# A change to a kernel

A Trainium2 kernel in raw Bass. Each change is traced through the code before it is run; then its result is given, and at the end why.

## The inputs

From the reference program:

~~~python
D_MODEL = 1024
BATCH = 1
SEQ = 2048
DEPTH = 1
HEAD_DIM = 64
W_A = D_MODEL // 4
W_B = D_MODEL // 2
W_C = D_MODEL // 4
NH_A = W_A // HEAD_DIM
NH_B = W_B // HEAD_DIM
NG_C = 4
G_C = W_C // NG_C
N_HEADS_TOTAL = NH_A + NH_B + W_C // HEAD_DIM
MIX_WIDTH = W_A + W_B + W_C
IN_COLS = 2 * W_A + 3 * W_B + W_C
CHUNK = 128
SB_BLOCK = 128
POOL_WINDOWS = (2, 4, 8, 16)
D_FF = ((8 * D_MODEL // 3) + 127) // 128 * 128
CONV_WIDTH = 3
EPS = 1e-6
kernel_name = "hybrid_sgu_stickbreak_pool_convffn"
_drawn_inputs = setup_inputs
def setup_inputs(seed: int = 0) -> dict:
    key = jax.random.key(seed)
    ks = jax.random.split(key, 16)
    f32 = jnp.float32
    def nrm(k, shape, scale):
        return jax.random.normal(k, shape, f32) * scale
    return {
        "x": nrm(ks[0], (BATCH, SEQ, D_MODEL), 1.0),
        "norm1_g": 1.0 + nrm(ks[1], (DEPTH, D_MODEL), 0.05),
        "w_in": nrm(ks[2], (DEPTH, D_MODEL, IN_COLS), D_MODEL ** -0.5),
        "sgu_norm_g": 1.0 + nrm(ks[3], (DEPTH, W_A), 0.05),
        "sgu_w": nrm(ks[4], (DEPTH, NH_A, CHUNK, CHUNK), 0.05),
        "sgu_b": 1.0 + nrm(ks[5], (DEPTH, NH_A, CHUNK), 0.05),
        "pool_w": nrm(ks[6], (DEPTH, NG_C, G_C, G_C), G_C ** -0.5),
        "pool_scale": 1.0 + nrm(ks[7], (DEPTH, W_C), 0.05),
        "mix_norm_g": 1.0 + nrm(ks[8], (DEPTH, MIX_WIDTH), 0.05),
        "w_o": nrm(ks[9], (DEPTH, MIX_WIDTH, D_MODEL), MIX_WIDTH ** -0.5),
        "norm2_g": 1.0 + nrm(ks[10], (DEPTH, D_MODEL), 0.05),
        "w_up": nrm(ks[11], (DEPTH, D_MODEL, 2 * D_FF), D_MODEL ** -0.5),
        "conv_w": nrm(ks[12], (DEPTH, CONV_WIDTH, 2 * D_FF), CONV_WIDTH ** -0.5),
        "conv_b": nrm(ks[13], (DEPTH, 2 * D_FF), 0.01),
        "w_down": nrm(ks[14], (DEPTH, D_FF, D_MODEL), D_FF ** -0.5),
        "final_g": 1.0 + nrm(ks[15], (D_MODEL,), 0.05),
    }
def setup_inputs(seed=0):
    import zlib
    import numpy as np
    out = dict(_drawn_inputs(seed))
    spreads = {}
    factors = {'sgu_norm_g': 8.0, 'sgu_b': 7.794, 'pool_scale': 3.039, 'conv_b': 8.0}
    for name, (base, spread) in spreads.items():
        noise = np.random.default_rng([zlib.crc32(name.encode()), seed]).standard_normal(out[name].shape)
        drawn = base * np.exp(spread * noise) if base else spread * noise
        out[name] = __import__('jax').numpy.asarray(drawn.astype(out[name].dtype))
    for name, factor in factors.items():
        out[name] = (out[name] * factor).astype(out[name].dtype)
    return out
~~~

## The kernel

This version passes the check below. Parts that the changes do not touch are left out, as marked.

~~~python
from contextlib import ExitStack
import concourse.bass as bass
from concourse import mybir
F32 = mybir.dt.float32
F32R = mybir.dt.float32r
ACT = mybir.ActivationFunctionType
ALU = mybir.AluOpType
AX_X = mybir.AxisListType.X
P = 128
S, D = 2048, 1024
KD = D // P
HD, NHB = 64, 8
NHT = 16
NB = S // P
TW = 512
NT = S // TW
BPT = TW // P
DFF = 2816
NF = DFF // P
EPS = 1e-6
FIRST_PIECES = 2
BIG = 1e30
QSCALE = HD ** -0.5
CHUNK_ORDER = [4, 8, 5, 9, 0, 6, 10, 1, 7, 11, 2, 3, 12, 13]
def attention_slots():
    return [(T, c, i, (i + 1) * P if c == T else TW) for T in range(NT) for c in range(T, -1, -1) for i in range(BPT)]
def split_products(pe, out, parts, first=True, last=True):
    n = len(parts)
    for i, (sh, sl, mh, ml) in enumerate(parts):
        pe.matmul(out, sh, mh, start=first and i == 0, stop=False)
        pe.matmul(out, sh, ml, start=False, stop=False)
        mm = pe.matmul(out, sl, mh, start=False, stop=last and i == n - 1)
    return mm
def project_norm(nc, io, mem):
    hT_hi, hT_lo, ident = mem["hT_hi"], mem["hT_lo"], mem["ident"]
    q_chunk, k_chunk = 0, 1
    with ExitStack() as ctx:
        def sb(name, shape, dt=F32):
            return ctx.enter_context(nc.sbuf_tensor("pn_" + name, shape, dt))
# ... lines 40 to 49 left out
        wv_hi = sb("wv_hi", [P, KD, 512], F32R)
        wv_lo = sb("wv_lo", [P, KD, 512], F32R)
        wc_raw = sb("wc_raw", [P, KD, P])
        wc_hi = sb("wc_hi", [P, KD, P], F32R)
        wc_lo = sb("wc_lo", [P, KD, P], F32R)
        chunk_hi, chunk_lo = ([own[:], old[:, 0:2].rearrange("p a (b c) -> p (a b) c", c=P)]
                              for own, old in ((wc_hi, wv_hi), (wc_lo, wv_lo)))
        staged = sb("staged", [P, 2, 2 * TW])
        v_out = [staged[:, n].rearrange("s (h a e) -> s h a e", h=NHB, a=2) for n in range(2)]
        qk_out = [staged[:, n].rearrange("c (a t) -> c a t", a=2) for n in range(2)]
        turned = [ctx.enter_context(nc.psum_tensor(f"pn_turned{i}", [P, TW], F32)) for i in range(4)]
# ... lines 61 to 69 left out
        turned_done, turned_high, turned_split = sem("turned_done"), sem("turned_high"), sem("turned_split")
# ... lines 71 to 75 left out
        def _(sp):
# ... lines 77 to 82 left out
            for k in range(KD):
# ... lines 84 to 90 left out
            sp.dma_start(wc_raw[:], io["w_chunks"][q_chunk]).then_inc(wc_loaded, 16)
            for b in range(NB):
# ... lines 93 to 95 left out
                sp.dma_start(io["v_hbm"][:, b // BPT, :, b % BPT, :].rearrange("h s e -> s h e"),
                             staged[:, b % 2].rearrange("s (h a) -> s h a", h=NHB)).then_inc(stored[b % 2], 16)
                if b == 1:
                    sp.wait_ge(wc_split, 1)
                    sp.dma_start(wc_raw[:], io["w_chunks"][k_chunk]).then_inc(wc_loaded, 16)
            for n in range(NQK):
                dst = io["q_hbm"] if n < NT else io["k_hbm"]
                cols = slice(n % NT * TW, (n % NT + 1) * TW)
                sp.wait_ge(prod_split, NB + n + 1)
                sp.dma_start(dst[:, 0:P, cols].rearrange("a c t -> c a t"),
                             staged[:, n % 2].rearrange("c (a t) -> c a t", a=2)).then_inc(stored[n % 2], 16)
            for slot in range(2):
                sp.wait_ge(stored[slot], 16 * (NB + NQK) // 2)
        @block.gpsimd
        def _(pool):
            pool.memset(ident[:], 0.0).then_inc(ident_zero, 1)
            pool.wait_ge(ident_zero, 1)
            pool.affine_select(out=ident[:], in_=ident[:], compare_op=ALU.not_equal, fill=1.0, base=0,
# ... lines 114 to 119 left out
            for k in range(KD):
# ... lines 121 to 125 left out
                pool.tensor_tensor(wv_lo[:, k], wv_raw[:, k % 2], wv_hi[:, k].bitcast(F32), ALU.subtract).then_inc(wv_split, 1)
            def split_chunk(n):
# ... lines 128 to 130 left out
                pool.tensor_tensor(chunk_lo[n], wc_raw[:], chunk_hi[n].bitcast(F32), ALU.subtract).then_inc(wc_split, 1)
# ... lines 132 to 138 left out
        def _(act):
            for b in range(NB + 2):
                if b < NB:
                    act.wait_ge(x_loaded[b % 2], 16 * (b // 2 + 1))
                    if b >= 2:
                        act.wait_ge(turned_done, 2 * (b - 1))
                    act.activation(xn[:, b % 2], x_in[:, b % 2], ACT.Square, accum_out=sumsq[:, b:b + 1]).then_inc(sumsq_done, 1)
                if 1 <= b <= NB:
                    for n in (2 * (b - 1), 2 * (b - 1) + 1):
                        act.wait_ge(turned_done, n + 1)
                        dst = hT_hi[:, 4 * (n % 2):4 * (n % 2) + 4, (b - 1) * P:b * P]
                        act.activation(dst, turned[n % 4][:].rearrange("p (k t) -> p k t", k=4), ACT.Copy).then_inc(turned_high, 1)
                if b >= 2:
# ... lines 152 to 155 left out
                    act.activation(v_out[n % 2][:, :, 0, :].bitcast(F32R), prod[n % 2][:].rearrange("p (h e) -> p h e", h=NHB),
                                   ACT.Copy).then_inc(prod_high, 1)
            for n in range(NQK):
                act.wait_ge(prod_done, NB + n + 1)
                act.wait_ge(stored[n % 2], 16 * ((NB + n) // 2))
                act.activation(qk_out[n % 2][:, 0].bitcast(F32R), prod[n % 2][:], ACT.Copy,
                               scale=QSCALE if n < NT else 1.0).then_inc(prod_high, 1)
        @block.vector
        def _(dve):
            dve.wait_ge(gain_loaded, 16)
            for b in range(NB + 2):
                if b < NB:
                    dve.wait_ge(sumsq_done, b + 1)
                    dve.tensor_scalar(meansq[:, b:b + 1], sumsq[:, b:b + 1], 1.0 / D, EPS, ALU.mult, ALU.add).then_inc(meansq_done, 1)
                    dve.wait_ge(rstd_done, b + 1)
                    dve.scalar_tensor_tensor(out=xn[:, b % 2], in0=x_in[:, b % 2], scalar=rstd[:, b:b + 1], in1=gain[:],
                                             op0=ALU.mult, op1=ALU.mult).then_inc(xn_done, 1)
                if 1 <= b <= NB:
                    for n in (2 * (b - 1), 2 * (b - 1) + 1):
                        dve.wait_ge(turned_high, n + 1)
                        ks = slice(4 * (n % 2), 4 * (n % 2) + 4)
                        dve.tensor_tensor(hT_lo[:, ks, (b - 1) * P:b * P], turned[n % 4][:].rearrange("p (k t) -> p k t", k=4),
                                          hT_hi[:, ks, (b - 1) * P:b * P].bitcast(F32), ALU.subtract).then_inc(turned_split, 1)
                if b >= 2:
                    n = b - 2
                    dve.wait_ge(prod_high, n + 1)
                    dve.tensor_tensor(v_out[n % 2][:, :, 1, :].bitcast(F32R), prod[n % 2][:].rearrange("p (h e) -> p h e", h=NHB),
                                      v_out[n % 2][:, :, 0, :], ALU.subtract).then_inc(prod_split, 1)
            for n in range(NQK):
                dve.wait_ge(prod_high, NB + n + 1)
                dve.scalar_tensor_tensor(out=qk_out[n % 2][:, 1].bitcast(F32R), in0=prod[n % 2][:], scalar=QSCALE if n < NT else 1.0,
                                         in1=qk_out[n % 2][:, 0], op0=ALU.mult, op1=ALU.subtract).then_inc(prod_split, 1)
        @block.tensor
        def _(pe):
            pe.wait_ge(ident_ready, 1)
            def turn(b):
                pe.wait_ge(xn_done, b + 1)
                for n in (2 * b, 2 * b + 1):
                    if n >= 4:
                        pe.wait_ge(turned_split, n - 3)
                    for j in range(4):
                        k = 4 * (n % 2) + j
                        mm = pe.transpose(turned[n % 4][:, j * P:(j + 1) * P], xn[:, b % 2, k * P:(k + 1) * P], ident[:])
                    mm.then_inc(turned_done, 1)
            turn(0)
            turn(1)
            for b in range(NB):
                if b == 0:
                    pe.wait_ge(wv_split, KD)
                pe.wait_ge(turned_split, 2 * b + 2)
                if b >= 2:
                    pe.wait_ge(prod_split, b - 1)
                ts = slice(b * P, (b + 1) * P)
                split_products(pe, prod[b % 2][:], [(hT_hi[:, k, ts], hT_lo[:, k, ts], wv_hi[:, k], wv_lo[:, k])
                                                    for k in range(KD)]).then_inc(prod_done, 1)
                if b + 2 < NB:
                    turn(b + 2)
            for n in range(NQK):
                T = n % NT
                pe.wait_ge(wc_split, n // NT + 1)
                pe.wait_ge(prod_split, NB + n - 1)
                ts = slice(T * TW, (T + 1) * TW)
                split_products(pe, prod[n % 2][:], [(chunk_hi[n // NT][:, k], chunk_lo[n // NT][:, k], hT_hi[:, k, ts],
                                                     hT_lo[:, k, ts]) for k in range(KD)]).then_inc(prod_done, 1)
def attend(nc, io, mem):
    hT_hi, hT_lo, ident = mem["hT_hi"], mem["hT_lo"], mem["ident"]
# ... lines 222 to 235 stand in the diff
    def ends_tile(s):
        _, c, i, _ = HEAD[s % PER_HEAD]
        return c == 0 and i == BPT - 1
    def tile_number(s):
        return sum(ends_tile(r) for r in range(s))
    with ExitStack() as ctx:
        def sb(name, shape, dt=F32):
            return ctx.enter_context(nc.sbuf_tensor("at_" + name, shape, dt))
        def sem(name):
            return ctx.enter_context(nc.semaphore("at_" + name))
# ... lines 246 to 252 stand in the diff
        q_t = sb("q_t", [P, 2, 2, TW], F32R)
        k_t = sb("k_t", [P, 2, TW], F32R)
# ... lines 255 to 268 stand in the diff
        scan_done, weight_done, carry_done = sem("scan_done"), sem("weight_done"), sem("carry_done")
        turned_done, turned_high, turned_split = sem("turned_done"), sem("turned_high"), sem("turned_split")
        av_done, y_copied, y_stored = sem("av_done"), sem("y_copied"), sem("y_stored")
        w_loaded, w_high, w_split = sem("w_loaded"), sem("w_high"), sem("w_split")
        fill_done, fill_high, fill_split, fill_stored = sem("fill_done"), sem("fill_high"), sem("fill_split"), sem("fill_stored")
        def pairs(engine, body):
            body(0)
            with engine.Fori(1, 3) as p:
                body(p)
            body(3)
        def has(p, s):
            return s < PER_PAIR and not (isinstance(p, int) and p == 0 and s < 0)
        def last(p):
            return isinstance(p, int) and p == 3
        block = ctx.enter_context(nc.Block())
        @block.sync
        def _(sp):
            def load_q(p, e, T):
                slot = T % 2
                for a in (1, 0):
                    for half in range(2):
                        sp.dma_start(q_t[half * HD:(half + 1) * HD, slot, a].bitcast(F32),
                                     io["q_hbm"][a, bass.ds(p * P + e * HD, HD), T * TW:(T + 1) * TW]).then_inc(q_loaded[slot], 16)
            def load_k(p, g):
                T, c, _, _ = HEAD[BPT * g % PER_HEAD]
                e = g // GROUPS
                for half in (1, 0):
                    sp.dma_start(k_t[half * HD:(half + 1) * HD, g % 2].bitcast(F32),
                                 io["k_hbm"][half, bass.ds(p * P + e * HD, HD), c * TW:(c + 1) * TW]).then_inc(k_loaded[g % 2], 16)
            def load_v(p, g):
                T, c, _, _ = HEAD[BPT * g % PER_HEAD]
                sp.dma_start(v_t[:, g % 2].bitcast(F32).rearrange("s j e -> s (j e)"),
                             io["v_hbm"][bass.ds(2 * p + g // GROUPS, 1), c].rearrange("h s j e -> s (h j e)")).then_inc(v_loaded[g % 2], 16)
            def store_y(p, s):
                e, T = s % PER_PAIR // PER_HEAD, HEAD[s % PER_HEAD][0]
                head = 2 * p + e if s >= 0 else 2 * p - 1
                sp.wait_ge(y_copied, p * 8 + tile_number(s) + 1 if s >= 0 else p * 8)
                sp.dma_start(io["o_hbm"][bass.ds(head, 1), :, T * TW:(T + 1) * TW].rearrange("h e t -> (h e) t"), y_out[:]).then_inc(y_stored, 16)
            def store_fill(p, f):
                sp.wait_ge(fill_split, p * NFILL + f + 1)
                cols = slice(f % NT * TW, (f % NT + 1) * TW)
                if last(p) or f // NT == 2:
                    row = p + (f // NT if last(p) else 0)
                    sp.dma_start(io["ap_hbm"][bass.ds(row, 1), :, cols].rearrange("n c t -> (n c) t"), staged[:, 0]).then_inc(fill_stored, 16)
                else:
                    dst = io["q_hbm"] if f // NT == 0 else io["k_hbm"]
                    sp.dma_start(dst[:, bass.ds(p * P + P, P), cols].rearrange("a c t -> c a t"), staged[:]).then_inc(fill_stored, 16)
            def pair(p):
                for g in range(2 * GROUPS):
                    s = BPT * g
                    T = HEAD[s % PER_HEAD][0]
                    if is_diag(s) and not (last(p) and s // PER_HEAD == 1 and T == NT - 1):
                        e, T1 = (s // PER_HEAD, T + 1) if T < NT - 1 else (s // PER_HEAD + 1, 0)
                        if has(p, s - 1):
                            sp.wait_ge(scores_done, p * PER_PAIR + s)
                        if e == 2:
                            sp.wait_ge(fill_stored, p * (NFILL * 16) + 8 * 16)
                        load_q(p, e, T1)
                    if not (last(p) and g == 2 * GROUPS - 1):
# ... lines 328 to 347 stand in the diff
            sp.dma_start(w_raw[:], io["w_chunks"][2]).then_inc(w_loaded, 16)
            pairs(sp, pair)
            store_y(3, PER_PAIR - 1)
            sp.wait_ge(y_stored, 16 * NHB * NT)
            sp.wait_ge(fill_stored, 16 * 4 * NFILL)
        @block.gpsimd
        def _(pool):
            pool.memset(y_out[:, 0:P], 0.0).then_inc(mask_zero, 1)
            pool.wait_ge(mask_zero, 1)
            pool.affine_select(out=y_out[:, 0:P], in_=y_out[:, 0:P], compare_op=ALU.is_gt, fill=-BIG, base=0,
                               pattern=[[-1, P]], channel_multiplier=1).then_inc(mask_set, 1)
            def pair(p):
                for s in range(PER_PAIR):
                    _, _, i, w = HEAD[s % PER_HEAD]
# ... lines 362 to 368 stand in the diff
        @block.scalar
        def _(act):
            def pair(p):
                for s in range(PER_PAIR + (TURN_LAG if last(p) else 0)):
                    if s < PER_PAIR:
                        _, _, i, w = HEAD[s % PER_HEAD]
                        at = p * PER_PAIR + s
# ... lines 376 to 391 stand in the diff
                        n0 = r % BPT * P if is_diag(r) else 0
                        at = p * PER_PAIR + r
                        act.wait_ge(turned_done, at + 1)
                        if has(p, r - 2):
                            act.wait_ge(av_done, at - 1)
                        act.activation(att_hi[:, r % 2, n0:TW], turned[r % 2][:, n0:TW], ACT.Copy).then_inc(turned_high, 1)
# ... lines 398 to 411 stand in the diff
                        dve.wait_ge(keep_done, at + 1)
                        if has(p, s - 2):
                            dve.wait_ge(carry_done, at - 1)
                        if is_diag(s):
                            dve.memset(product[:, s % 2, w:w + 1], 1.0)
                            n = w
                        else:
                            n = w + 1
# ... lines 420 to 426 stand in the diff
                        if not (isinstance(p, int) and p == 0 and tiles == 0):
                            dve.wait_ge(y_stored, (p * 8 + tiles) * 16)
                        dve.tensor_copy(y_out[:], y_acc[:]).then_inc(y_copied, 1)
                    for f in range(NFILL):
# ... lines 431 to 442 stand in the diff
                        dve.wait_ge(turned_high, p * PER_PAIR + r + 1)
# ... lines 444 to 463 stand in the diff
            def scores(p, s):
                T, _, i, w = HEAD[s % PER_HEAD]
                g = s // BPT
                if i == 0:
                    pe.wait_ge(k_loaded[g % 2], 32 * (p * GROUPS + g // 2 + 1))
# ... lines 469 to 481 stand in the diff
                if j == 0:
                    pe.wait_ge(weight_done, p * PER_PAIR + r + BPT)
                if has(p, r - 2):
# ... lines 485 to 491 stand in the diff
                n0 = j * P if is_diag(r) else 0
                pe.wait_ge(turned_split, p * PER_PAIR + r + 1)
                if j == 0:
                    pe.wait_ge(v_loaded[g % 2], 16 * (p * GROUPS + g // 2 + 1))
                starts = is_diag(r) and j == 0
                if starts:
                    tiles = tile_number(r)
                    if not (isinstance(p, int) and p == 0 and tiles == 0):
                        pe.wait_ge(y_copied, p * 8 + tiles)
                v = v_t[:, g % 2, j]
                pe.matmul(y_acc[:, n0:TW], v, att_hi[:, r % 2, n0:TW], start=starts, stop=False)
                pe.matmul(y_acc[:, n0:TW], v, att_lo[:, r % 2, n0:TW], start=False,
                          stop=ends_tile(r % PER_PAIR)).then_inc(av_done, 1)
            def project(p, s):
                for f in range(NFILL):
                    part = s - FILL_START[f]
                    if not 0 <= part < FILL_STEPS:
                        continue
                    w, T = f // NT, f % NT
# ... lines 511 to 524 stand in the diff
                for s in range(PER_PAIR + (AV_LAG if last(p) else 0)):
                    if s < PER_PAIR:
                        scores(p, s)
                    if has(p, s - TURN_LAG):
                        turn(p, s - TURN_LAG)
                    if has(p, s - AV_LAG):
                        multiply_v(p, s - AV_LAG)
                    if s < PER_PAIR:
                        project(p, s)
            pe.wait_ge(mask_ready, 1)
            pairs(pe, pair)
HALO = 16
POOL_WINDOWS = (2, 4, 8, 16)
def mix(nc, io, mem):
    ident = mem["ident"]
    with ExitStack() as ctx:
        def sb(name, shape, dt=F32):
            return ctx.enter_context(nc.sbuf_tensor("mx_" + name, shape, dt))
        def sem(name):
            return ctx.enter_context(nc.semaphore("mx_" + name))
        def sem2(name):
            return [sem(name + "0"), sem(name + "1")]
        wo_raw = mem["wo_raw"]
        wo_hi, wo_lo = sb("wo_hi", [P, KD, D], F32R), sb("wo_lo", [P, KD, D], F32R)
# ... lines 549 to 553 left out
        yT_hi, yT_lo = sb("yT_hi", [P, 2, KD, P], F32R), sb("yT_lo", [P, 2, KD, P], F32R)
        xn = sb("xn", [P, D])
        h_out = sb("h_out", [P, 2, 2, KD, P])
# ... lines 557 to 569 left out
        gelu_turned, y_b, small = (ctx.enter_context(nc.psum_tensor("mx_" + n, [P, TW], F32)) for n in ("gelu_turned", "y_b", "small"))
        turned = ctx.enter_context(nc.psum_tensor("mx_turned", [P, 2, TW], F32))
# ... lines 572 to 585 left out
        def pipeline(engine, slot, start, end):
            for b in range(start, 4):
                slot(b // 2, b % 2)
            with engine.Fori(2, 6) as i:
                slot(i, 0)
                slot(i, 1)
            for b in range(12, end + 1):
                slot(b // 2, b % 2)
# ... lines 594 to 600 left out
        WO_SHARE = {(-2, 1): range(0, 3), (-1, 0): range(3, 6), (-1, 1): range(6, KD)}
        block = ctx.enter_context(nc.Block())
        @block.sync
        def _(sp):
            def tokens(k):
                return bass.ds(k * P, P)
# ... lines 607 to 609 left out
            def load_p(k, q):
                if early(k):
                    src, dst = io["ap_hbm"][4:6, :, 0:P], p_t[:, q, :, HALO:HALO + P]
                else:
                    src, dst = io["ap_hbm"][4:6, :, bass.ds(k * P - HALO, HALO + P)], p_t[:, q]
# ... lines 615 to 617 left out
            def load_for_ffn_up():
                for half in range(2):
                    sp.dma_start(mem["w_raw"][:, half], io["w_up"][0, half].rearrange("c k m -> c (k m)")).then_inc(mem["w_loaded"][half], 16)
                for q in range(2):
                    sp.wait_ge(h_stored[q], 32 * BPT // 2)
                for piece in range(FIRST_PIECES):
                    ks = slice(piece * KD // FIRST_PIECES, (piece + 1) * KD // FIRST_PIECES)
                    for a in range(2):
                        sp.dma_start(mem["first_tile"][:, a, ks].bitcast(F32), io["h2_hbm"][a, ks, :, 0:TW].rearrange("k c t -> c k t")).then_inc(mem["first_loaded"][piece], 16)
            def slot(i, parity):
# ... lines 628 to 663 left out
            for g in range(4):
                rows = slice(g % 2 * HD, g % 2 * HD + HD)
# ... lines 666 to 670 left out
            pipeline(sp, slot, -3, NB + 1)
# ... lines 672 to 675 left out
        def _(pool):
# ... lines 677 to 682 left out
            def add_windows(k, h, q):
                tok, p = p_t[:, q], HALO + P
                lo, hi = slice(0, HD), slice(HD, P)
# ... lines 686 to 706 left out
            def slot(i, parity):
# ... lines 708 to 717 left out
                if at:
                    inverse_root(y_stat, ymean_done, ystd_done, at[0])
                    pool.wait_ge(yn_done, at[0] + 1)
                    pool.tensor_tensor(y_t[:, at[2]], y_t[:, at[2]], mix_g[:], ALU.mult).then_inc(yg_done, 1)
            pool.wait_ge(halo_zero, 2)
            pipeline(pool, slot, -3, NB + 1)
        @block.scalar
        def _(act):
            def slot(i, parity):
# ... lines 727 to 731 left out
                if at:
                    k, h, q = at
                    for n in range(2):
# ... lines 735 to 737 left out
                        act.activation(h_out[:, q, 0, 4 * n:4 * n + 4].bitcast(F32R),
                                       turned[:, n].rearrange("p (k t) -> p k t", k=4), ACT.Copy).then_inc(hT_high, 1)
                at = stage(i, parity, 2)
                if at:
# ... lines 742 to 745 left out
                    act.activation(y_t[:, q, 256:768], y_b[:], ACT.Copy).then_inc(yb_copied, 1)
# ... lines 747 to 759 left out
                if at:
                    k, h, q = at
                    for n in range(2):
# ... lines 763 to 765 left out
                        act.activation(yT_hi[:, q, 4 * n:4 * n + 4], turned[:, n].rearrange("p (k t) -> p k t", k=4),
                                       ACT.Copy).then_inc(yT_high, 1)
# ... lines 768 to 771 left out
                if isinstance(i, int) and (i, parity) in WO_SHARE:
                    for k in WO_SHARE[i, parity]:
                        act.wait_ge(wo_loaded[k // 4], 16)
                        act.activation(wo_hi[:, k], wo_raw[:, k], ACT.Copy).then_inc(wo_high, 1)
            pipeline(act, slot, -3, NB + 1)
        @block.vector
        def _(dve):
            dve.tensor_copy(two_ident[0:HD], ident[0:HD, 0:HD]).then_inc(const_ready, 1)
            dve.tensor_copy(two_ident[HD:P], ident[HD:P, HD:P]).then_inc(const_ready, 1)
            dve.wait_ge(const_loaded, 16 * N_CONST)
            def mean_plus_eps(stat, n, done):
                dve.tensor_scalar(stat[:, 1], stat[:, 0], 1.0 / n, EPS, ALU.mult, ALU.add).then_inc(done, 1)
# ... lines 784 to 787 left out
            def add_residual(k, h, q, n):
                cols = slice(n * TW, (n + 1) * TW)
# ... lines 790 to 792 left out
                dve.tensor_tensor(x_t[:, q, cols], proj[:, n], x_t[:, q, cols], ALU.add).then_inc(x2_done, 1)
            def slot(i, parity):
# ... lines 795 to 798 left out
                if at:
                    k, h, q = at
                    for n in range(2):
                        dve.wait_ge(hT_high, k * 2 + n + 1)
                        dve.tensor_tensor(h_out[:, q, 1, 4 * n:4 * n + 4].bitcast(F32R), turned[:, n].rearrange("p (k t) -> p k t", k=4),
                                          h_out[:, q, 0, 4 * n:4 * n + 4], ALU.subtract).then_inc(hT_split, 1)
                if heads:
# ... lines 806 to 811 left out
                    dve.tensor_tensor(mean[:], window[:], (inv_first if early(k) else inv_rest)[:], ALU.mult).then_inc(mean_done, 1)
# ... lines 813 to 815 left out
                    dve.tensor_tensor(pooled[:], mean[:], p_t[:, q, :, HALO:HALO + P], ALU.subtract).then_inc(pooled_done, 1)
                    dve.wait_ge(vstd_done, k + 1)
                    dve.tensor_tensor(per_head(v_n[:], 4), per_head(gelu_turned[:, 256:512], 4), spread(v_stat[:, 2], 4), ALU.mult).then_inc(vn_done, 1)
# ... lines 819 to 821 left out
                if heads:
                    dve.wait_ge(vn_done, k + 1)
                    dve.tensor_tensor(v_g[:], v_n[:], sgu_g[:], ALU.mult).then_inc(vg_done, 1)
                if second_norm:
                    k, h, q = second_norm
                    dve.wait_ge(xstd_done, k + 1)
                    dve.scalar_tensor_tensor(out=xn[:], in0=x_t[:, q], scalar=x_stat[:, 2], in1=norm2_g[:],
                                             op0=ALU.mult, op1=ALU.mult).then_inc(xn_done, 1)
# ... lines 830 to 859 left out
        def _(pe):
            def project(k, q, n):
# ... lines 862 to 867 left out
                cols = slice(n * TW, (n + 1) * TW)
                split_products(pe, proj[:, n], [(yT_hi[:, q, c], yT_lo[:, q, c], wo_hi[:, c, cols], wo_lo[:, c, cols])
                                                for c in range(KD)]).then_inc(proj_done, 1)
            def turn(src, done):
                for n in range(2):
                    for j in range(4):
                        c = 4 * n + j
                        mm = pe.transpose(turned[:, n, j * P:(j + 1) * P], src[:, c * P:(c + 1) * P], ident[:])
                    mm.then_inc(done, 1)
            def slot(i, parity):
# ... lines 878 to 888 left out
                if at:
# ... lines 890 to 896 left out
                    for j in range(2):
                        mm = pe.matmul(small[:, 256 + j * P:256 + (j + 1) * P], pooled[:, j], pool_w[:, j], start=True, stop=True)
# ... lines 899 to 903 left out
                if at:
# ... lines 905 to 908 left out
                    for j in range(4):
                        mm = pe.transpose(gelu_turned[:, j * P:(j + 1) * P], a_t[:, q, j], ident[:])
# ... lines 911 to 914 left out
                    for j in range(NHB):
                        mm = pe.matmul(y_b[:, j * HD:(j + 1) * HD], o_t[:, q, j], two_ident[:], start=True, stop=True)
# ... lines 917 to 928 left out
def ffn_up(nc, io, mem):
    with ExitStack() as ctx:
        def sb(name, shape, dt=F32):
            return ctx.enter_context(nc.sbuf_tensor("up_" + name, shape, dt))
# ... lines 933 to 936 left out
        w_raw = mem["w_raw"][:].rearrange("c n (k m) -> c n k m", k=KD)
        w_hi, w_lo = sb("w_hi", [P, 2, KD, P], F32R), sb("w_lo", [P, 2, KD, P], F32R)
# ... lines 939 to 944 left out
        w_loaded, first_loaded, gated_stored = mem["w_loaded"], mem["first_loaded"], mem["gated_stored"]
        w_high, w_split = sem("w_high"), sem("w_split")
# ... lines 947 to 949 left out
        LAST = NF - 1
        def tile_cols(T, back=0):
# ... lines 952 to 954 left out
        def _(sp):
# ... lines 956 to 978 left out
        def _(pool):
            def split(c, half):
                pool.wait_ge(w_high, c * 2 + half + 1)
                pool.tensor_tensor(w_lo[:, half], w_raw[:, half], w_hi[:, half].bitcast(F32), ALU.subtract).then_inc(w_split, 1)
            def gate(c):
# ... lines 984 to 1003 left out
        def _(act):
# ... lines 1005 to 1009 left out
            def last_tap(c, half):
# ... lines 1011 to 1013 left out
                act.activation(z_c[:, half], z[half][:], ACT.Identity, bias=per_channel(c, half, 3),
                               scale=per_channel(c, half, 2)).then_inc(tap2_done, 1)
# ... lines 1016 to 1031 left out
            for half in range(2):
                for T in range(NT):
                    act.wait_ge(z_done[half], LAST * NT + T + 1)
                    act.activation(z_c[:, half, tile_cols(T)], z[half][:, tile_cols(T)], ACT.Identity, bias=per_channel(LAST, half, 3),
                                   scale=per_channel(LAST, half, 2)).then_inc(tap2_done, 1)
# ... lines 1037 to 1040 left out
        def _(dve):
            def taps(c, half, n, cols):
                for tap, done, ready in ((1, tap1_done, tap2_done), (0, conv_done, tap1_done)):
                    back = 2 - tap
# ... lines 1045 to 1057 left out
        def _(pe):
            def product(half, T):
                cols = slice(T * TW, (T + 1) * TW)
# ... lines 1061 to 1082 left out
def ffn_down(nc, io, mem):
    with ExitStack() as ctx:
        def sb(name, shape, dt=F32):
            return ctx.enter_context(nc.sbuf_tensor("dn_" + name, shape, dt))
# ... lines 1087 to 1090 left out
        w_first, w_rest = mem["w_raw"], sb("w_rest", [P, NF - 2, D])
        w_hi, w_lo = sb("w_hi", [P, 2, D], F32R), sb("w_lo", [P, 2, D], F32R)
# ... lines 1093 to 1099 left out
        acc = [ctx.enter_context(nc.psum_tensor(f"dn_acc{j}", [P, D], F32)) for j in range(BPT)]
        w_loaded, g_loaded, gated_stored = mem["down_loaded"], mem["g_loaded"], mem["gated_stored"]
# ... lines 1102 to 1106 left out
        HEAD = 4
# ... lines 1108 to 1124 left out
        def _(sp):
# ... lines 1126 to 1150 left out
        def _(pool):
# ... lines 1152 to 1169 left out
        def _(act):
# ... lines 1171 to 1195 left out
        def _(dve):
# ... lines 1197 to 1227 left out
        def _(pe):
            def step(T, n, q, start, stop):
                pe.wait_ge(split_done, n * 2 + 2)
                for j in range(BPT):
# ... lines 1232 to 1234 left out
                    for half in range(2):
                        cols = slice(half * TW, (half + 1) * TW)
                        mm = split_products(pe, acc[j][:, cols], [(g_hi[:, q, t], g_lo[:, q, t], w_hi[:, q, cols], w_lo[:, q, cols])],
# ... lines 1238 to 1253 left out
def build(nc, io, upto=5):
    def hbm(name, shape):
        io[name] = nc.dram_tensor(name, shape, F32, kind="Internal").ap()
# ... lines 1257 to 1264 left out
    with ExitStack() as ctx:
        mem = {"ident": ctx.enter_context(nc.sbuf_tensor("ident", [P, P], F32))}
        with ExitStack() as front:
            for n in ("hT_hi", "hT_lo"):
                mem[n] = front.enter_context(nc.sbuf_tensor(n, [P, KD, S], F32R))
# ... lines 1270 to 1274 left out
        with nc.sbuf_tensor("wo_raw", [P, KD, D], F32) as mem["wo_raw"]:
            pass
        for n, shape, dt in (("first_tile", [P, 2, KD, TW], F32R), ("w_raw", [P, 2, D], F32), ("g_raw", [P, 2, TW], F32), ("gated", [P, S], F32)):
            mem[n] = ctx.enter_context(nc.sbuf_tensor(n, shape, dt))
        mem["w_loaded"] = [sem("w_up_loaded0"), sem("w_up_loaded1")]
# ... lines 1280 to 1324 left out
    io = {n: nc.dram_tensor(f"in_{n}", v.shape, F32, kind="ExternalInput").ap() for n, v in arrays.items()}
# ... lines 1326 to 1329 left out
~~~

## The check

Each version is built for the chip and then run in the instruction-level simulator with its race detector on. The run must end, and the outputs must be finite and agree with the reference within bounds. A version can fail by a data race, a semaphore race, a deadlock, NaN or inf, wrong values, a read of memory that it has not written, or a refusal by the build. The simulator fills memory that was never written with NaN and refuses most reads of bytes that still belong to an earlier tile. The race detector takes semaphore waits and drains, with what follows from them, as order. Queue order serves between TensorE's matmuls and transposes, except in the row-tile case below; on another engine it does not order a compute instruction's write after an earlier compute instruction's read, whatever the distance. It also counts as data races, when nothing orders them, two engines on one PSUM bank and 32-partition quadrant, reads included; two matmuls from different row tiles of one tiling mode into one bank and quadrant; and two Pool instructions in which different Q7 cores both read or both write the same 16 partitions, the cores being counted from each operand's start partition. A wait on an engine's compute instruction covers its earlier compute instructions. Most reads of SBUF or PSUM bytes last written under another tensor's name are refused, padding included.

## Change 1, to the kernel above

~~~diff
--- before.py
+++ after.py
@@ -222,14 +222,17 @@
     HEAD = attention_slots()
     PER_HEAD, PER_PAIR = len(HEAD), 2 * len(HEAD)
     GROUPS = PER_HEAD // BPT
-    TURN_LAG, AV_LAG, OUT_LAG = 5, 7, 8
+    TURN_LAG, AV_LAG = 7, 9
     NFILL = 12
-    FILL_START = [2 + f * (PER_PAIR - 2) // NFILL for f in range(NFILL)]
     FILL_STEPS = 6
     MM_PER_STEP = 3 * KD // FILL_STEPS
-    SPLIT_HIGH, SPLIT_LOW, SPLIT_AFTER = [10, 37, 79], [12, 39, 79], [-4, 4, 12]
-    CHUNK_SLOT = [0, 1, 0]
-    LOAD_RAW = [1, 4, 11]
+    CHUNK_START = [1, 28, 55]
+    FILL_START = [CHUNK_START[f // NT] + f % NT * FILL_STEPS for f in range(NFILL)]
+    SPLIT = [25, 52, 79]
+    LOAD_RAW = [1, 8, 15]
+    Z_RING, W_RING = 3, 3
+    def before_in_ring(n, ring, length):
+        return n - ring if n >= ring else n - length + (length - 1 - n) // ring * ring
     def is_diag(s):
         T, c, _, _ = HEAD[s % PER_HEAD]
         return c == T
@@ -246,7 +249,7 @@
         def bank(name):
             return ctx.enter_context(nc.psum_tensor("at_" + name, [P, TW], F32))
         keep = sb("keep", [P, BPT, TW + 1])
-        weight = sb("weight", [P, 2 * BPT, TW])
+        weight = sb("weight", [P, W_RING * BPT, TW])
         product = sb("product", [P, 2, TW + 1])
         att_hi = sb("att_hi", [P, 2, TW], F32R)
         att_lo = sb("att_lo", [P, 2, TW], F32R)
@@ -255,14 +258,14 @@
         v_t = sb("v_t", [P, 2, BPT, 2 * HD], F32R)
         y_out = sb("y_out", [P, TW])
         w_raw = sb("w_raw", [P, KD, P])
-        w_hi = sb("w_hi", [P, 2, KD, P], F32R)
-        w_lo = sb("w_lo", [P, 2, KD, P], F32R)
+        w_hi = sb("w_hi", [P, KD, P], F32R)
+        w_lo = sb("w_lo", [P, KD, P], F32R)
         staged = sb("staged", [P, 2, TW])
         ident_r = sb("ident_r", [P, P], F32R)
         mask_r = sb("mask_r", [P, P], F32R)
-        z = [bank(f"z{i}") for i in range(BPT)]
+        z = [bank(f"z{i}") for i in range(Z_RING)]
         turned = [bank(f"turned{i}") for i in range(2)]
-        y_acc, filled = bank("y_acc"), bank("filled")
+        y_acc, filled = bank("y_acc"), [bank(f"filled{i}") for i in range(2)]
         q_loaded, k_loaded, v_loaded = ([sem(f"{n}_loaded{i}") for i in range(2)] for n in "qkv")
         mask_zero, mask_set, mask_ready = sem("mask_zero"), sem("mask_set"), sem("mask_ready")
         scores_done, keep_done, gate_done = sem("scores_done"), sem("keep_done"), sem("gate_done")
@@ -328,20 +331,20 @@
                         if not (isinstance(p, int) and p == 0 and g == 0):
                             sp.wait_ge(scores_done, p * PER_PAIR + s)
                         load_k(p, g + 1)
+                    for w in range(3):
+                        if g == LOAD_RAW[w] and not (last(p) and w == 2):
+                            sp.wait_ge(w_split, p * 3 + w + 1)
+                            sp.dma_start(w_raw[:], io["w_chunks"][bass.ds(p * 3 + w + 3, 1)].rearrange("n c k m -> c (n k) m")).then_inc(w_loaded, 16)
+                    for r in range(-AV_LAG, PER_PAIR):
+                        if ends_tile(r % PER_PAIR) and (r + AV_LAG + 1) // BPT == g and has(p, r):
+                            store_y(p, r)
+                    for f in range(NFILL):
+                        if g == min((FILL_START[f] + FILL_STEPS + 1) // BPT, 2 * GROUPS - 1):
+                            store_fill(p, f)
                     if not (isinstance(p, int) and p == 0 and g < 2):
                         sp.wait_ge(av_done, p * PER_PAIR + s - BPT)
                     if not (isinstance(p, int) and p == 0 and g == 0):
                         load_v(p, g)
-                    for w in range(3):
-                        if g == LOAD_RAW[w] and not (last(p) and w == 2):
-                            sp.wait_ge(w_split, p * 3 + w + 1)
-                            sp.dma_start(w_raw[:], io["w_chunks"][bass.ds(p * 3 + w + 3, 1)].rearrange("n c k m -> c (n k) m")).then_inc(w_loaded, 16)
-                    for f in range(NFILL):
-                        if g == min(-(-(FILL_START[f] + 8) // BPT), 2 * GROUPS - 1):
-                            store_fill(p, f)
-                    for r in range(-BPT, PER_PAIR):
-                        if ends_tile(r % PER_PAIR) and -(-(r + OUT_LAG + 1) // BPT) == g and has(p, r):
-                            store_y(p, r)
             load_q(0, 0, 0)
             load_k(0, 0)
             load_v(0, 0)
@@ -362,7 +365,7 @@
                     at = p * PER_PAIR + s
                     pool.wait_ge(scan_done, at + 1)
                     pool.wait_ge(gate_done, at + 1)
-                    gate = weight[:, s % (2 * BPT), 0:w]
+                    gate = weight[:, s // BPT % W_RING * BPT + i, 0:w]
                     pool.tensor_tensor(gate, product[:, s % 2, 1:w + 1], gate, ALU.mult).then_inc(weight_done, 1)
                     pool.tensor_copy(keep[:, i, TW:TW + 1], product[:, s % 2, 0:1]).then_inc(carry_done, 1)
             pairs(pool, pair)
@@ -376,16 +379,18 @@
                         act.wait_ge(scores_done, at + 1)
                         if has(p, s - BPT):
                             act.wait_ge(scan_done, at - BPT + 1)
-                        act.activation(keep[:, i, 0:w], z[i][:, 0:w], ACT.Sigmoid, scale=-1.0).then_inc(keep_done, 1)
-                        if has(p, s - i - BPT * 2):
-                            act.wait_ge(turned_done, at - i - BPT)
-                        act.activation(weight[:, s % (2 * BPT), 0:w], z[i][:, 0:w], ACT.Sigmoid).then_inc(gate_done, 1)
+                        act.activation(keep[:, i, 0:w], z[s % Z_RING][:, 0:w], ACT.Sigmoid, scale=-1.0).then_inc(keep_done, 1)
+                        g = s // BPT
+                        before = before_in_ring(g, W_RING, 2 * GROUPS)
+                        if i == 0 and has(p, before):
+                            act.wait_ge(turned_done, p * PER_PAIR + before * BPT + BPT)
+                        act.activation(weight[:, g % W_RING * BPT + i, 0:w], z[s % Z_RING][:, 0:w], ACT.Sigmoid).then_inc(gate_done, 1)
                     for f in range(8):
                         if s == FILL_START[f] + FILL_STEPS and not last(p):
                             act.wait_ge(fill_done, p * NFILL + f + 1)
                             if has(p, f - 1):
                                 act.wait_ge(fill_stored, (p * NFILL + f) * 16)
-                            act.activation(staged[:, 0].bitcast(F32R), filled[:], ACT.Copy,
+                            act.activation(staged[:, 0].bitcast(F32R), filled[f % 2][:], ACT.Copy,
                                            scale=QSCALE if f < NT else 1.0).then_inc(fill_high, 1)
                     r = s - TURN_LAG
                     if has(p, r):
@@ -398,14 +403,13 @@
             pairs(act, pair)
         @block.vector
         def _(dve):
-            def split_high(n, slot):
+            def split(n):
                 dve.wait_ge(w_loaded, 16 * n)
-                dve.tensor_copy(w_hi[:, slot], w_raw[:]).then_inc(w_high, 1)
-            def split_low(n, slot):
+                dve.tensor_copy(w_hi[:], w_raw[:]).then_inc(w_high, 1)
                 dve.wait_ge(w_high, n)
-                dve.tensor_tensor(w_lo[:, slot], w_raw[:], w_hi[:, slot].bitcast(F32), ALU.subtract).then_inc(w_split, 1)
+                dve.tensor_tensor(w_lo[:], w_raw[:], w_hi[:].bitcast(F32), ALU.subtract).then_inc(w_split, 1)
             def pair(p):
-                for s in range(PER_PAIR + (OUT_LAG + 1 if last(p) else 0)):
+                for s in range(PER_PAIR + (AV_LAG if last(p) else 0)):
                     if s < PER_PAIR:
                         _, _, i, w = HEAD[s % PER_HEAD]
                         at = p * PER_PAIR + s
@@ -420,7 +424,7 @@
                         back = keep[:, i, 0:n][:, ::-1]
                         dve.tensor_tensor_scan(product[:, s % 2, 0:n][:, ::-1], back, back, 1.0,
                                                ALU.mult, ALU.bypass).then_inc(scan_done, 1)
-                    r = s - OUT_LAG
+                    r = s - AV_LAG
                     if has(p, r) and ends_tile(r % PER_PAIR):
                         dve.wait_ge(av_done, p * PER_PAIR + r + 1)
                         tiles = tile_number(r) if r >= 0 else -1
@@ -431,12 +435,12 @@
                         if s == FILL_START[f] + FILL_STEPS:
                             if f < 8 and not last(p):
                                 dve.wait_ge(fill_high, p * 8 + f + 1)
-                                dve.scalar_tensor_tensor(out=staged[:, 1].bitcast(F32R), in0=filled[:], scalar=QSCALE if f < NT else 1.0,
+                                dve.scalar_tensor_tensor(out=staged[:, 1].bitcast(F32R), in0=filled[f % 2][:], scalar=QSCALE if f < NT else 1.0,
                                                          in1=staged[:, 0], op0=ALU.mult, op1=ALU.subtract).then_inc(fill_split, 1)
                             else:
                                 dve.wait_ge(fill_done, p * NFILL + f + 1)
                                 dve.wait_ge(fill_stored, (p * NFILL + f) * 16)
-                                dve.tensor_copy(staged[:, 0], filled[:]).then_inc(fill_split, 1)
+                                dve.tensor_copy(staged[:, 0], filled[f % 2][:]).then_inc(fill_split, 1)
                     r = s - TURN_LAG
                     if has(p, r):
                         n0 = r % BPT * P if is_diag(r) else 0
@@ -444,20 +448,13 @@
                         dve.tensor_tensor(att_lo[:, r % 2, n0:TW], turned[r % 2][:, n0:TW], att_hi[:, r % 2, n0:TW].bitcast(F32),
                                           ALU.subtract).then_inc(turned_split, 1)
                     for w in range(3):
-                        n = p * 3 + w + 2
-                        if last(p) and w == 2:
-                            continue
-                        if s == SPLIT_HIGH[w]:
-                            if has(p, SPLIT_AFTER[w]):
-                                dve.wait_ge(fill_done, p * NFILL + SPLIT_AFTER[w])
-                            split_high(n, CHUNK_SLOT[(w + 1) % 3])
-                        if s == SPLIT_LOW[w]:
-                            split_low(n, CHUNK_SLOT[(w + 1) % 3])
+                        if s == SPLIT[w] and not (last(p) and w == 2):
+                            dve.wait_ge(fill_done, p * NFILL + (w + 1) * NT)
+                            split(p * 3 + w + 2)
             dve.wait_ge(mask_set, 1)
             dve.tensor_copy(mask_r[:], y_out[:, 0:P])
             dve.tensor_copy(ident_r[:], ident[:]).then_inc(mask_ready, 1)
-            split_high(1, CHUNK_SLOT[0])
-            split_low(1, CHUNK_SLOT[0])
+            split(1)
             pairs(dve, pair)
         @block.tensor
         def _(pe):
@@ -469,13 +466,15 @@
                     if is_diag(s):
                         tiles = tile_number(s)
                         pe.wait_ge(q_loaded[T % 2], 64 * (p * 4 + tiles // 2 + 1))
-                if has(p, s - BPT):
-                    pe.wait_ge(gate_done, p * PER_PAIR + s - BPT + 1)
+                before = before_in_ring(s, Z_RING, PER_PAIR)
+                if has(p, before):
+                    pe.wait_ge(gate_done, p * PER_PAIR + before + 1)
+                bank = z[s % Z_RING]
                 keys = k_t[:, g % 2, 0:w]
-                pe.matmul(z[i][:, 0:w], q_t[:, T % 2, 0, i * P:(i + 1) * P], keys, start=True, stop=False)
-                mm = pe.matmul(z[i][:, 0:w], q_t[:, T % 2, 1, i * P:(i + 1) * P], keys, start=False, stop=not is_diag(s))
+                pe.matmul(bank[:, 0:w], q_t[:, T % 2, 0, i * P:(i + 1) * P], keys, start=True, stop=False)
+                mm = pe.matmul(bank[:, 0:w], q_t[:, T % 2, 1, i * P:(i + 1) * P], keys, start=False, stop=not is_diag(s))
                 if is_diag(s):
-                    mm = pe.matmul(z[i][:, w - P:w], ident_r[:], mask_r[:], start=False, stop=True)
+                    mm = pe.matmul(bank[:, w - P:w], ident_r[:], mask_r[:], start=False, stop=True)
                 mm.then_inc(scores_done, 1)
             def turn(p, r):
                 j = r % BPT
@@ -485,7 +484,7 @@
                     pe.wait_ge(turned_split, p * PER_PAIR + r - 1)
                 for i in range(j if is_diag(r) else 0, BPT):
                     mm = pe.transpose(turned[r % 2][:, i * P:(i + 1) * P],
-                                      weight[:, (r // BPT % 2) * BPT + i, j * P:(j + 1) * P], ident[:])
+                                      weight[:, r // BPT % W_RING * BPT + i, j * P:(j + 1) * P], ident[:])
                 mm.then_inc(turned_done, 1)
             def multiply_v(p, r):
                 j, g = r % BPT, r // BPT
@@ -511,14 +510,13 @@
                     if part == 0:
                         if T == 0:
                             pe.wait_ge(w_split, p * 3 + w + 1)
-                        if has(p, f - 1):
-                            pe.wait_ge(fill_split, p * NFILL + f)
-                    slot = CHUNK_SLOT[w]
+                        if has(p, f - 2):
+                            pe.wait_ge(fill_split, p * NFILL + f - 1)
                     for m in range(part * MM_PER_STEP, (part + 1) * MM_PER_STEP):
                         k, kind = m // 3, m % 3
-                        wt = (w_hi, w_hi, w_lo)[kind][:, slot, k]
+                        wt = (w_hi, w_hi, w_lo)[kind][:, k]
                         ht = (hT_hi, hT_lo, hT_hi)[kind][:, k, T * TW:(T + 1) * TW]
-                        mm = pe.matmul(filled[:], wt, ht, start=m == 0, stop=m == 3 * KD - 1)
+                        mm = pe.matmul(filled[f % 2][:], wt, ht, start=m == 0, stop=m == 3 * KD - 1)
                     if part == FILL_STEPS - 1:
                         mm.then_inc(fill_done, 1)
             def pair(p):
~~~

### Trace

1. The hunks of change 1, in order.
- Constants: `TURN_LAG` 5→7, `AV_LAG` 7→9, and `OUT_LAG` goes. New names are `CHUNK_START`, `SPLIT`, `Z_RING, W_RING = 3, 3` and `before_in_ring`; `FILL_START` and `LOAD_RAW` get new values.
- Buffers: `weight` grows to 12 rows of TW, `w_hi`/`w_lo` lose their two-slot dimension, `z` has 3 banks, and `filled` has 2.
- sync: raw-weight loads, `store_y` and `store_fill` now come before `load_v`.
- gpsimd: `gate` is indexed by the ring of 3 groups.
- scalar: z is read by `s % Z_RING`, one `turned_done` wait per group, `filled[f % 2]`.
- vector: a single `split(n)` at `SPLIT`, y copy at `AV_LAG`, `filled[f % 2]`.
- tensor: z ring wait on `gate_done`, transposes from the new weight ring, `project` waits on `f - 2`.

2. Sizes. A head has 4+8+12+16 = 40 slots, so PER_HEAD = 40, PER_PAIR = 80, GROUPS = 10, and a pair has 20 groups. `weight` gains 4·512·4 = 8192 bytes per partition; `w_hi` and `w_lo` each lose 8·128·4 = 4096. The net is zero. PSUM is 3 + 2 + 1 + 2 = 8 banks, exactly what the Trainium skill's PSUM page gives. No space refusal follows.

3. Ring arithmetic for z. `before_in_ring(s, 3, 80)` gives s−3 for s ≥ 3. For s = 0: −80 + 78 = −2, old slot 78, 78%3 = 0. For s = 1: −1, slot 79, bank 1. For s = 2: 2−80+75 = −3, slot 77, bank 2. The PE waits for `gate_done` of exactly the last user, and the gate follows the `keep` activation on ACT, so both reads are covered. z is safe.

4. Ring arithmetic for weight. For group 0: −20 + 18 = −2, old group 18, row set 0. Group 1: −1, old group 19, set 1. Group 2: −3, old group 17. The bytes named are right. Inside a pair the distance is 3 groups, but at a pair boundary groups 0 and 1 reuse rows only 2 groups old, because 20 is not a multiple of 3. Does the longer `TURN_LAG` allow that wait?

5. Inside a pair. At s = 4g ACT waits for turns through r = 4(g−3)+3 = 4g−9. The PE issues `turn(4g-9)` in its iteration 4g−2. That turn waits for `turned_split` through r−2 = 4g−11, whose `turned_high` comes in ACT iteration 4g−4, already past. For g = 3 in pair 0: wait for turn 3, issued at PE iteration 10, needing split 1, produced in iteration 8. No cycle there.

6. Boundary, p = 1, s = 0 (first trip of `engine.Fori(1, 3)`; p is not a Python int, so `has(p, -2)` is true). ACT runs `keep`, then `act.wait_ge(turned_done, p * PER_PAIR + before * BPT + BPT)` with value 80 − 8 + 4 = 76. Pair 0 ends at PE iteration 79 with `turn(72)`, so `turned_done` can reach 73 there. In pair 1:
- iteration 0 turns r = −7 (slot 73), count 74. Its wait is `turned_split` ≥ 80−7−1 = 72, met in pair 0.
- iteration 1 turns r = −6, count 75. Its wait is 73, and DVE's last split of pair 0 is r = 72, which makes 73. Met.
- iteration 2 turns r = −5, count 76. Its wait is `pe.wait_ge(turned_split, p * PER_PAIR + r - 1)` = 74, the split of slot 73.

7. Who makes split 73? DVE does it at pair 1, s = 0 with r = −7, after `dve.wait_ge(turned_high, p * PER_PAIR + r + 1)` = 74. Who makes `turned_high` 74? ACT, at pair 1, s = 0, `r = s - TURN_LAG` = −7, by `act.activation(att_hi[:, r % 2, n0:TW], ...)`. In program order that stands after the gate activation and after the wait for 76. ACT cannot pass its own wait; the PSUM page says the ScalarE queue is strict FIFO.

8. The circle: ACT waits for `turned_done` 76; PE `turn(-5)` waits for `turned_split` 74; DVE waits for `turned_high` 74; ACT supplies that only after its wait. Could another path raise the count? `turned_done` is incremented only in `turn`, once per r, in order, and no other instruction adds to `turned_split` or `turned_high` in the printed lines. The scores for slots 0 to 2 wait for gates only of the previous pair, and PE's other waits on the way are met from pair 0, so PE does reach the stuck turn. Nothing depends on timing. The old code with lag 5 asked for a turn two groups back too, but needed only `turned_high(4g-7)`, done in iteration 4g−2, earlier than s = 4g.

9. Does pair 0 itself run cleanly up to there? Fills 0 to 3 start at 1, 7, 13, 19 and end at 24; `SPLIT[0]` = 25 waits for `fill_done` 4 before overwriting `w_hi`/`w_lo`, and fill 4 starts at 28 after `w_split` 2. The last chunk ends at 73+5 = 78, then `SPLIT[2]` = 79 waits for 12. `w_raw` is reloaded only after `w_split`. `filled[f % 2]` is reused after `fill_split` of f−2, which follows both readers. In pair 0 groups 0 to 2 skip the weight wait by `has`, being first uses.

10. Moved sync stores: `store_y` at group g satisfies r+10 ≤ 4g+3, so the copy is at DVE iteration at most 4g+2, whose scores use key group g, loaded in the sync iteration before. `store_fill` similarly needs DVE iteration at most 4g+2, or s = 79 for f = 11 at group 19. Neither blocks a key load it depends on. `load_v(g)` waits for `multiply_v(4g-5)` at PE iteration 4g+4, with keys g+1 already requested. These close.

11. Weighing: the printed lines show no race or bad read before the pair boundary. The cycle of step 8 occurs on every schedule, at the first slot of pair 1, with ACT, DVE and PE each holding a wait that only the next can meet. The forecast is that the kernel hangs there.

Verdict before the run: it deadlocks (chance of passing: 3 in 100).

### Result

The version failed with a data race.

~~~text
RaceCondition: Single-core race (core 0)
READ(at_weight) without proper synchronization with prior op WRITE(at_weight) which is Pool instruction #201, but this READ is only synchronized with Pool instructions through #200.
Prior Instruction I-2571 :  PL TensorTensor wait:S[at_gate_done]>=78 out=[dt.float32@at_weight_set+2560:[[6144, 128], [1, 512]]] in=[dt.float32@at_product_set+514:[[1026, 128], [1, 512]], dt.float32@at_weight_set+2560:[[6144, 128], [1, 512]]] op=AluOpType.mult  update:S[at_weight_done]++1
Current Instruction I-8352 :  PE Matmult out=[dt.float32@at_turned1_set+128:[[512, 128], [1, 128]]] in=[dt.float32@ident_set:[[128, 128], [1, 128]], dt.float32@at_weight_set+2688:[[6144, 128], [1, 128]]] start_tensor_calc=True stop_tensor_calc=True is_transpose=True tile_size=(128, 128) tile_position=(0, 0) 
~~~

## Trying a fix

Pool's multiply for slot 77 (`gate_done` 78, group 19, set 1) writes row 5. The PE transpose into `turned1` reads row 5 at block 1: it is `turn(1, -7)`, really slot 73 of group 18, set 0. Change 1 indexes it `r // BPT % W_RING`, and -2 % 3 is 1; 20 groups are no multiple of 3. PE's `weight_done` wait of 76 stops at slot 75, so the read is both early and of wrong rows. The index must first be reduced modulo `2 * GROUPS`. The cycle of steps 6 to 8 stands behind it: groups 0 and 1 reuse sets two groups old. Both are diagonal: slot i overwrites only blocks 0 to i, needing only turns 0 to i. Waiting for those keeps lag 7 and ring 3.

~~~diff
--- before.py
+++ after.py
@@ -383,6 +383,6 @@
                         g = s // BPT
                         before = before_in_ring(g, W_RING, 2 * GROUPS)
-                        if i == 0 and has(p, before):
-                            act.wait_ge(turned_done, p * PER_PAIR + before * BPT + BPT)
+                        if (i == 0 or is_diag(s)) and has(p, before):
+                            act.wait_ge(turned_done, p * PER_PAIR + before * BPT + (i + 1 if is_diag(s) else BPT))
                         act.activation(weight[:, g % W_RING * BPT + i, 0:w], z[s % Z_RING][:, 0:w], ACT.Sigmoid).then_inc(gate_done, 1)
                     for f in range(8):
@@ -485,5 +485,5 @@
                 for i in range(j if is_diag(r) else 0, BPT):
                     mm = pe.transpose(turned[r % 2][:, i * P:(i + 1) * P],
-                                      weight[:, r // BPT % W_RING * BPT + i, j * P:(j + 1) * P], ident[:])
+                                      weight[:, r // BPT % (2 * GROUPS) % W_RING * BPT + i, j * P:(j + 1) * P], ident[:])
                 mm.then_inc(turned_done, 1)
             def multiply_v(p, r):
~~~

Groups -2 and -1 now read sets 0 and 1, where groups 18 and 19 were written. At pair 1, slot 0 waits for `turned_done` 73, reached in PE iteration 79 of pair 0; slot 1 needs iteration 0, and slots 4 to 7 need iterations 3 to 6. Group 2 needs turn -9, already made. No cycle remains among these, and no buffer grows. The risk is a fault in the moved stores or left-out lines, hidden until now. Chance of passing: 87 in 100.

The patched version passed the check.

The run confirms the two hunks together: race gone, and the run ends. Neither was tested alone, so it does not prove that the wait hunk was needed, though steps 6 to 8 recount; the patched version was not run on a chip. The patch cures the fault. It gives up the single `turned_done` wait per group: a diagonal group now waits at each of its four slots.

## Why change 1 failed

The deciding rule is Python's modulo on a negative group number: the writers count from slot 0 of their pair and the reader counts below it, so both name one set only when the ring divides the 20 groups. The version before had `(r // BPT % 2)`, and 20 is even. By the code a chip would be harmed too: the wrong group's weights are read, unordered with Pool's write.

The trace in hindsight. Step 4 is false where it says "The bytes named are right". It checked `before_in_ring` against the writers and assumed that the reader used the same rows; for group 19, too, −1 % 3 = 2 stands against the writers' 1. Step 4 had even noted that 20 is not a multiple of 3.

Step 6 walks over this very turn, counts its semaphore as met and never computes its row. Step 11's forecast of a hang as the first failure falls with it, since `turn(-7)` issues before `turn(-5)`, where the predicted hang closes.

The cycle of steps 6 to 8 recounts correctly: 76, 74, 74, with ACT's copy after its own wait. It is a second fault that no run showed, as the race stopped the check first. The patched version lacks it: at pair 1 slot 0 waits for 80 − 8 + 1 = 73, which pair 0 already supplies, and slot 3, the first to wait for 76, comes after the ACT copy that `turn(-5)` needs.

To carry over. When a ring length stops dividing the period of a loop whose lagged indices go negative, evaluate the reader's index at the negative slot and the writer's at the slot of the previous pass that it stands for, and compare rows as well as counting waits.
